# A change to a kernel

A Trainium2 kernel in raw Bass. Each change is traced through the code before it is run; then its result is given, and at the end why.

## The inputs

From the reference program:

~~~python
D_MODEL = 1024
BATCH = 1
SEQ = 1024
DEPTH = 1
CHUNK = 64
Q_BLOCK = 128
DIFF_HEADS = 4
DIFF_DH = 64
DIFF_QK_W = DIFF_HEADS * 2 * DIFF_DH
DIFF_V_W = DIFF_HEADS * 2 * DIFF_DH
GLA_HEADS = 4
GLA_DK = 64
GLA_DV = 128
GLA_QK_W = GLA_HEADS * GLA_DK
GLA_V_W = GLA_HEADS * GLA_DV
GLA_RANK = 16
GLA_GATE_NORM = 16.0
IN_WIDTHS = (DIFF_QK_W, DIFF_QK_W, DIFF_V_W,
             GLA_QK_W, GLA_QK_W, GLA_V_W, GLA_V_W, GLA_RANK,
             D_MODEL, D_MODEL)
IN_WIDTH = sum(IN_WIDTHS)
N_EXPERTS = 32
TOP_K = 4
D_FF = D_MODEL
SWIGLU_LIMIT = 7.0
SWIGLU_ALPHA = 1.702
MOE_BLOCK = 128
N_MOD = 6
EPS = 1e-6
kernel_name = 'hybrid_diffattn_gla_moe_block'
_drawn_inputs = setup_inputs
def setup_inputs(seed: int = 0) -> dict:
    key = jax.random.key(seed)
    ks = jax.random.split(key, 26)
    f32 = jnp.float32
    L, D, E, F = DEPTH, D_MODEL, N_EXPERTS, D_FF
    def nrm(k, shape, scale):
        return jax.random.normal(k, shape, f32) * scale
    return {
        'x': nrm(ks[0], (BATCH, SEQ, D), 1.0),
        'c': nrm(ks[1], (BATCH, D), 1.0),
        'w_ada': nrm(ks[2], (L, D, N_MOD * D), D ** -0.5),
        'b_ada': nrm(ks[3], (L, N_MOD * D), 0.02),
        'norm1_g': 1.0 + nrm(ks[4], (L, D), 0.1),
        'w_in': nrm(ks[5], (L, D, IN_WIDTH), D ** -0.5),
        'lambda_q1': nrm(ks[6], (L, DIFF_DH), 0.1),
        'lambda_k1': nrm(ks[7], (L, DIFF_DH), 0.1),
        'lambda_q2': nrm(ks[8], (L, DIFF_DH), 0.1),
        'lambda_k2': nrm(ks[9], (L, DIFF_DH), 0.1),
        'diff_norm_g': 1.0 + nrm(ks[10], (L, 2 * DIFF_DH), 0.1),
        'w_alpha_up': nrm(ks[11], (L, GLA_RANK, GLA_QK_W), GLA_RANK ** -0.5),
        'b_alpha': nrm(ks[12], (L, GLA_QK_W), 0.1),
        'gla_norm_g': 1.0 + nrm(ks[13], (L, GLA_DV), 0.1),
        'w_branch_diff': nrm(ks[14], (L, DIFF_V_W, D), DIFF_V_W ** -0.5),
        'w_branch_gla': nrm(ks[15], (L, GLA_V_W, D), GLA_V_W ** -0.5),
        'w_out': nrm(ks[16], (L, D, D), D ** -0.5),
        'norm2_g': 1.0 + nrm(ks[17], (L, D), 0.1),
        'w_router': nrm(ks[18], (L, D, E), D ** -0.5),
        'b_router': nrm(ks[19], (L, E), 0.01),
        'w_gate_up': nrm(ks[20], (L, E, D, 2 * F), D ** -0.5),
        'b_gate_up': nrm(ks[21], (L, E, 2 * F), 0.01),
        'w_down': nrm(ks[22], (L, E, F, D), F ** -0.5),
        'b_down': nrm(ks[23], (L, E, D), 0.01),
        'final_norm_g': 1.0 + nrm(ks[24], (D,), 0.1),
    }
def setup_inputs(seed=0):
    import zlib
    import numpy as np
    out = dict(_drawn_inputs(seed))
    spreads = {}
    factors = {'lambda_q1': 125.968,
     'lambda_k2': 142.472,
     'b_gate_up': 8.0,
     'b_down': 8.0,
     'lambda_k1': 5.047}
    for name, (base, spread) in spreads.items():
        noise = np.random.default_rng([zlib.crc32(name.encode()), seed]).standard_normal(out[name].shape)
        drawn = base * np.exp(spread * noise) if base else spread * noise
        out[name] = jnp.asarray(drawn.astype(out[name].dtype))
    for name, factor in factors.items():
        out[name] = (out[name] * factor).astype(out[name].dtype)
    return out
~~~

## The kernel

This version passes the check below. Parts that the changes do not touch are left out, as marked.

~~~python
import math
from contextlib import ExitStack
import concourse.bass as bass
from concourse import mybir
F32 = mybir.dt.float32
F32R = mybir.dt.float32r
I32 = mybir.dt.int32
U32 = mybir.dt.uint32
ALU = mybir.AluOpType
ACT = mybir.ActivationFunctionType
AX = mybir.AxisListType.X
P = 128
D = 1024
SEQ = 1024
KT = D // P
NT = SEQ // P
CHUNK = 64
HEADS = 4
DH = 64
DV = 128
RANK = 16
NE = 32
TOPK = 4
FF = 1024
# ... lines 25 to 30 left out
SLOTS = 2
# ... lines 32 to 47 left out
    def __init__(self, eng, sem, base=0):
        self.eng, self.sem, self.base, self.n = eng, sem, base, 0
# ... lines 50 to 63 left out
def phase_modulate(nc, m):
    sem, sb = m.sem, m.scoped
# ... lines 66 to 71 left out
    with ExitStack() as ctx:
# ... lines 73 to 102 left out
        kept = sem("m_kept")
# ... lines 104 to 137 left out
        def _(act):
# ... lines 139 to 146 left out
            for half in range(2):
# ... lines 148 to 154 left out
                act.activation(st[:, 1, ts], st[:, 0, ts], ACT.Sqrt, scale=1.0 / D, bias=m.eps[:, 0:1]).then_inc(root_done, 1)
            for k in range(KT):
                act.wait_ge(turned, k + 1)
                act.activation(vt[:, k], pt[:, k % TURNED], ACT.Copy).then_inc(kept, 1)
            def high(k):
# ... lines 160 to 163 left out
                act.activation(m.hTH[:, k], vt[:, k], ACT.Copy).then_inc(hi_done, 1)
            for k in range(KT):
# ... lines 166 to 168 left out
                if value_by_act(k):
                    act.wait_ge(kept, k + 1)
                    act.activation(vt[:, k], vt[:, k], ACT.Identity, scale=vec[:, 1, k:k + 1], bias=vec[:, 0, k:k + 1]).then_inc(v_act, 1)
# ... lines 172 to 175 left out
        def _(pool):
# ... lines 177 to 180 left out
            pool.memset(m.eps[:], EPS).then_inc(const_done, 1)
            pool.memset(one[:], 1.0).then_inc(const_done, 1)
        @block.vector
        def _(dve):
# ... lines 185 to 202 left out
            def normalise(half):
                ts = slice(half * NT // 2, (half + 1) * NT // 2)
                dve.wait_ge(root_done, half + 1)
                dve.reciprocal(st[:, 2, ts], st[:, 1, ts]).then_inc(inverse, 1)
# ... lines 207 to 218 left out
            def value(k):
                if not value_by_act(k):
                    dve.wait_ge(kept, k + 1)
# ... lines 222 to 242 left out
        def _(pe):
# ... lines 244 to 258 left out
            def turn(k):
                if k >= TURNED:
                    pe.wait_ge(kept, k - TURNED + 1)
# ... lines 262 to 287 left out
def phase_project(nc, m):
    sem, sb = m.sem, m.scoped
    with ExitStack() as ctx:
# ... lines 291 to 296 left out
        ones = sb(ctx, "ones_mod", [P, P], F32)
# ... lines 298 to 329 left out
        def _(sp):
# ... lines 331 to 335 left out
            sp.dma_start(m.mod[:], m.b_ada[:, 2 * D:5 * D].to_broadcast([P, 3 * D])).then_inc(bada_in, 16)
            sp.dma_start(m.gate2[:], m.b_ada[:, 5 * D:6 * D].to_broadcast([P, D])).then_inc(bada_in, 16)
            for q in range(CHUNKS):
                for x in range(UNITS):
# ... lines 340 to 343 left out
                    if u == PARTS:
                        sp.wait_ge(part_done, PARTS)
                        sp.dma_start(g2, m.norm2_g.to_broadcast([P, D])).then_inc(g2_in, 16)
# ... lines 347 to 355 left out
        def _(act):
            def piece(q, k):
                if k == 0 and q:
                    act.wait_ge(raw_in[q % 2], 16 * ((q + 1) // 2))
                act.activation(wH[:, q % 2, k], raw[:, q % 2, k], ACT.Copy).then_inc(hi, 1)
            for k in range(KT):
                piece(0, k)
            for q in range(CHUNKS):
                for x in range(UNITS):
# ... lines 365 to 373 left out
                    else:
                        if q == SWISH + 1 and x == 0:
                            act.wait_ge(evac, q * UNITS)
                        act.activation(outb[:, x % 4], ps[:, x % 4], ACT.Copy).then_inc(evac, 1)
        @block.vector
        def _(dve):
# ... lines 380 to 394 left out
            dve.memset(ones[:], 1.0).then_inc(ones_set, 1)
# ... lines 396 to 444 left out
def phase_attention(nc, m):
    sem, sb = m.sem, m.scoped
    G = 4
    with ExitStack() as ctx:
# ... lines 449 to 454 left out
        bias = sb(ctx, "a_bias", [P, 2, SEQ], F32)
# ... lines 456 to 464 left out
        kept = sb(ctx, "a_kept", [P, 2 * NT, DV], F32)
        nrm = sb(ctx, "a_nrm", [P, 3, 2 * NT], F32)
# ... lines 467 to 487 left out
        score = sem("a_score")
# ... lines 489 to 499 left out
        rstd = sem("a_rstd")
# ... lines 501 to 533 left out
        def _(sp):
            def lambdas():
                for j, w in enumerate((m.lambda_q1, m.lambda_k1, m.lambda_q2, m.lambda_k2)):
                    sp.dma_start(lam4[:, j], w.to_broadcast([P, DH])).then_inc(once_in, 16)
# ... lines 538 to 582 left out
        def _(pe):
            def score_of(i0, b, i):
# ... lines 585 to 589 left out
                for p in range(2):
# ... lines 591 to 594 left out
                    ins.then_inc(score, 1)
# ... lines 596 to 666 left out
        def _(dve):
# ... lines 668 to 671 left out
            for h in range(2):
                slope = 2.0 ** (-8.0 * (h + 1) / HEADS)
                dve.tensor_scalar(bias[:, h], dist, -slope * DH ** 0.5, None, ALU.mult).then_inc(bias_done, 1)
# ... lines 675 to 694 left out
            def body(i0):
                v = Count(dve, vec, start + PER * i0)
                def bias_of(b, i):
# ... lines 698 to 701 left out
                    for p in range(2):
                        wait_apart(dve, score, 2 * u + p + 1)
# ... lines 704 to 718 left out
                def keep(b, i):
                    u = of(b, i) + U * i0
                    dve.wait_ge(pv, u + U + 1)
                    dve.tensor_copy(kept[:, of(b, i)], pO[:, 0]).then_inc(kept_done, 1)
                def norm_of(g):
                    dve.wait_ge(rstd, i0 + 1)
                    dve.wait_ge(turned_o, U // G * i0 + g + 1)
                    units = slice(g * G, (g + 1) * G)
                    dve.tensor_tensor(on[:, g % 2], kept[:, units], nrm[:, 2, units].unsqueeze(2).to_broadcast([P, G, DV]), ALU.mult).then_inc(normed, 1)
# ... lines 728 to 767 left out
        def _(act):
            def gate_high(g):
# ... lines 770 to 772 left out
                act.activation(wH[:, g % 2].rearrange("p k n -> p (k n)"), raw[:].rearrange("p k n -> p (k n)"), ACT.Copy).then_inc(gate_hi, 1)
            def gate_evacuate(i0, k):
# ... lines 775 to 779 left out
                act.activation(outb[r], pG[r], ACT.Copy).then_inc(gate_out, 1)
# ... lines 781 to 787 left out
            def body(i0):
# ... lines 789 to 796 left out
                def copy_of(b, i):
# ... lines 798 to 800 left out
                    act.activation(aT[:, 0:(i + 1) * P], pT[:, 0:(i + 1) * P], ACT.Copy).then_inc(aT_done, 1)
                def square_of(b, i):
# ... lines 803 to 805 left out
                    act.activation(sq[:], kept[:, of(b, i)], ACT.Square, accum_out=nrm[:, 0, of(b, i):of(b, i) + 1]).then_inc(sumsq, 1)
                def high_of(g):
# ... lines 808 to 810 left out
                    act.activation(to, pQ[:].rearrange("p j n -> p (j n)"), ACT.Copy, scale=m.cols[:, 0:1]).then_inc(hi, 1)
                seq = [(b, i) for b in range(2) for i in range(NT)]
                for n in range(U + 1):
# ... lines 814 to 817 left out
                    if i0 == 0 and n == 0:
                        act.wait_ge(lam_done, 4)
                        act.activation(lam[:, 2:4], lam[:, 0:2], ACT.Exp).then_inc(lame_done, 1)
# ... lines 821 to 826 left out
                    if i0 == 0 and n == 1:
                        act.wait_ge(rank_in, 16)
                        act.activation(rank_hi[:], rank_raw[:], ACT.Copy).then_inc(rank_hi_done, 1)
                square_of(*seq[U - 1])
                act.wait_ge(sumsq, U * i0 + U + 1)
                act.activation(nrm[:, 1], nrm[:, 0], ACT.Ln, scale=1.0 / DV, bias=m.eps[:, 0:1]).then_inc(logd, 1)
                act.wait_ge(logd, i0 + 1)
                act.activation(nrm[:, 2], nrm[:, 1], ACT.Exp, scale=-0.5).then_inc(rstd, 1)
# ... lines 835 to 843 left out
def phase_gla(nc, m):
    sem, sb = m.sem, m.scoped
    HALF = NT // 2
    with ExitStack() as ctx:
# ... lines 848 to 870 left out
        kept = sb(ctx, "g_kept", [P, NT, HEADS, DV], F32)
# ... lines 872 to 902 left out
        rooted = sem("g_rooted")
# ... lines 904 to 917 left out
        def _(sp):
            sp.dma_start(lr[:], m.lrT[:, :]).then_inc(once_in, 16)
            sp.dma_start(wup[:], m.w_alpha_up[0]).then_inc(once_in, 16)
            sp.dma_start(bal[:], m.b_alpha.to_broadcast([P, 256])).then_inc(once_in, 16)
# ... lines 922 to 962 left out
        def _(pe):
# ... lines 964 to 980 left out
            def score(a, b):
                pe.wait_ge(qsT_done, a + 1)
                for h in range(HEADS):
                    r = slice((h % 2) * DH, (h % 2 + 1) * DH)
                    ins = pe.matmul(pA[:, h % 2, h // 2], qsT[r, b, 2 + h // 2], qsT[r, b, h // 2], start=True, stop=True)
                ins.then_inc(scores, 1)
# ... lines 987 to 1009 left out
            def step(a, ab, t, tb, more):
# ... lines 1011 to 1017 left out
                if a is not None:
                    score(a, ab)
# ... lines 1020 to 1032 left out
        def _(act):
            def softplus():
                for j in range(2):
                    half = slice(j * HALF, (j + 1) * HALF)
                    act.wait_ge(abs_done, j + 1)
                    act.activation(za[:, half], za[:, half], ACT.Exp, scale=-1.0).then_inc(exp_abs, 1)
                for j in range(2):
                    half = slice(j * HALF, (j + 1) * HALF)
                    act.wait_ge(exp_abs, j + 1)
                    act.activation(za[:, half], za[:, half], ACT.Ln, bias=1.0).then_inc(soft_done, 1)
            def decay_exps(a, b, reused):
                act.wait_ge(sums_done, a + 1)
                act.wait_ge(scaled_done, 3 * a + 1)
                act.activation(ex[:, 0], pG[:, 0], ACT.Exp)
                act.activation(ex[:, 1], pG[:, 0], ACT.Exp, scale=-1.0)
                act.activation(ex[:, 2], pG[:, 1], ACT.Exp)
                if reused:
                    act.wait_ge(state_done, 4 * a - 2)
                act.activation(dec[:, b], pz[:, 256:260], ACT.Exp).then_inc(exp_done, 1)
            def copy_turned(a, b):
                act.wait_ge(turned, a + 1)
                act.activation(qsT[:, b], pT[:], ACT.Copy).then_inc(qsT_done, 1)
# ... lines 1055 to 1058 left out
            def high(t):
                act.wait_ge(turned_o, t + 1)
                act.activation(m.gTH[:, :, t * P:(t + 1) * P], pQ[t % 2][:].rearrange("p a n -> p (a n)").rearrange("p (h n) -> p h n", h=HEADS),
                               ACT.Copy, scale=m.cols[:, 1:2]).then_inc(hi, 1)
# ... lines 1063 to 1074 left out
            act.activation(root[:], sums_of[:], ACT.Sqrt, scale=1.0 / DV, bias=m.eps[:, 0:1]).then_inc(rooted, 1)
# ... lines 1076 to 1078 left out
        def _(dve):
# ... lines 1080 to 1084 left out
            for j in range(2):
                half = slice(j * HALF, (j + 1) * HALF)
                dve.wait_ge(z_done, (j + 1) * HALF)
                dve.tensor_tensor(zb[:, half], pZ[j][:].rearrange("p a b n -> p (a b n)").rearrange("p (t n) -> p t n", t=HALF),
                                  bal[:].unsqueeze(1).to_broadcast([P, HALF, 256]), ALU.add).then_inc(z_biased, 1)
# ... lines 1090 to 1097 left out
            def scale(a, b):
# ... lines 1099 to 1112 left out
            def gate(t, b):
                dve.wait_ge(squared, t + 1)
                dve.wait_ge(v_in[b], 16 * (t - b) + 32)
                dve.tensor_tensor(kept[:, t].rearrange("p (b a) n -> p a b n", a=2), pO[:, :, 0:2],
                                  gr[:, b].rearrange("p (b a n) -> p a b n", b=2, a=2), ALU.mult).then_inc(gated, 1)
            def sum_squares(t, b):
                dve.reduce_sum(sums_of[:, t], sq[:, b], axis=AX).then_inc(summed, 1)
            def norm(t):
                if t >= 2:
                    dve.wait_ge(turned_o, t - 1)
                dve.tensor_tensor(on[:, t % 2], kept[:, t], root[:, t].unsqueeze(2).to_broadcast([P, HEADS, DV]), ALU.mult).then_inc(normed, 1)
# ... lines 1124 to 1129 left out
            def step(a, ab, t, tb, more):
                if a is not None:
                    scale(a, ab)
# ... lines 1133 to 1142 left out
            dve.wait_ge(rooted, 1)
            dve.reciprocal(root[:], root[:]).then_inc(inverse, 1)
# ... lines 1145 to 1153 left out
def phase_merge(nc, m):
    sem, sb = m.sem, m.scoped
    with ExitStack() as ctx:
# ... lines 1157 to 1189 left out
        def _(sp):
# ... lines 1191 to 1194 left out
            def gates(q, b):
                sp.wait_ge(lo, 2 * q + 2)
                for j in range(2):
                    sp.dma_start(gate[:, b, j], m.gatesT.rearrange("(j a) r n -> j (a r) n", j=2)[j, bass.ds(q * P, P), :]).then_inc(gate_in[b], 16)
# ... lines 1199 to 1202 left out
            with sp.Fori(0, KT // 2 - 1) as i:
                for b in range(2):
                    q = 2 * i + b
                    sp.wait_ge(wlo, q + 3)
                    load_branches(m, sp, b, bass.ds((q + 2) * P, P), raw_in[b])
# ... lines 1208 to 1210 left out
        def _(act):
            act.sem_inc(unit, 4)
            def weights(q, b):
                act.wait_ge(raw_in[b], 16 * (q - b) + 32)
                act.wait_ge(unit, 2 * q + 2)
                act.activation(wH[:, b].rearrange("p k n -> p (k n)"), raw[:, b].rearrange("p j k n -> p (j k n)"), ACT.Copy).then_inc(whi, 1)
            def rest(q, b):
                act.wait_ge(gate_in[b], 16 * (q - b) + 32)
                act.activation(gate[:, b], gate[:, b], ACT.Sigmoid).then_inc(gate_on, 1)
                for half in range(2):
                    u = 2 * q + half
                    act.wait_ge(summed, u + 1)
                    act.activation(m.mTH[:, bass.ds(q, 1), half * N:(half + 1) * N].rearrange("p a n -> p (a n)"), mg[:, half], ACT.Copy).then_inc(hi, 1)
            tiles_ahead(act, weights, rest)
        @block.vector
        def _(dve):
# ... lines 1227 to 1230 left out
            def rest(q, b):
                dve.wait_ge(gate_on, q + 1)
                for half in range(2):
# ... lines 1234 to 1241 left out
                    to = (slice(None), bass.ds(q, 1), cols)
# ... lines 1243 to 1259 left out
def routing_tiles(m, ctx, name, rank_ps=None):
    r, sb, sem = Memory(), m.scoped, m.sem
# ... lines 1262 to 1264 left out
    r.sh = sb(ctx, name + "_sh", [P, 2, TOPK], F32)
    r.tot = sb(ctx, name + "_tot", [P, 2, 1], F32)
    r.hot = sb(ctx, name + "_hot", [P, 2, TOPK, NE], F32)
    r.mask = sb(ctx, name + "_mask", [P, 2, NE], F32)
    r.rank = sb(ctx, name + "_rank", [P, NE], F32)
    r.at = sb(ctx, name + "_at", [P, TOPK, NE], F32)
    r.slot = sb(ctx, name + "_slot", [P, 2, TOPK], F32)
    r.slotu = m.slotu
# ... lines 1273 to 1278 left out
    r.masked = sem(name + "_masked")
    r.counted = sem(name + "_counted")
    r.weighed = sem(name + "_weighed")
# ... lines 1282 to 1288 stand in the diff
    return r
def select_experts(dve, v, m, r, t, n):
    b = t % 2
    logits = m.logits[:, t]
    v.step(dve.max(r.top[:, b], logits))
    v.step(dve.max_index(r.idx[:, b], r.top[:, b], logits))
    dve.tensor_scalar(r.sh[:, b], r.top[:, b, 0:TOPK], r.top[:, b, 0:1], None, ALU.subtract).then_inc(r.shifted, 1)
    v.step(dve.tensor_copy(r.idf[:, b], r.idx[:, b]))
    for k in range(TOPK):
# ... lines 1298 to 1311 left out
    v.step(dve.reduce_sum(r.tot[:, b], r.sh[:, b], axis=AX))
    v.step(dve.reciprocal(r.tot[:, b], r.tot[:, b]))
    w = m.entry[:, :, t, 2].bitcast(F32)
    dve.tensor_scalar(w, r.sh[:, b], r.tot[:, b], None, ALU.mult).then_inc(r.entered, 1)
def weigh_experts(dve, v, m, r, t, n):
    b = t % 2
    w = m.entry[:, :, t, 2].bitcast(F32)
# ... lines 1319 to 1322 left out
    for k in range(1, TOPK):
        ins = dve.scalar_tensor_tensor(out=r.wc[:, b], in0=r.hot[:, b, k], scalar=w[:, k:k + 1], in1=r.wc[:, b], op0=ALU.mult, op1=ALU.add)
        if k < TOPK - 1:
# ... lines 1326 to 1328 left out
def find_slots(dve, v, m, r, t, n):
    b = t % 2
    dve.wait_ge(r.ranked, n + 1)
    dve.tensor_copy(r.rank[:], r.rank_ps).then_inc(r.rank_kept, 1)
    dve.wait_ge(r.rank_kept, n + 1)
    for k in range(TOPK):
        v.inc(dve.tensor_tensor(r.at[:, k], r.hot[:, b, k], r.rank[:], ALU.mult))
# ... lines 1336 to 1343 stand in the diff
    dve.tensor_copy(m.wcT[:, t], r.ps[0:NE, 1]).then_inc(r.wc_kept, 1)
def rank_tokens(pe, m, r, t, n):
    b = t % 2
    pe.wait_ge(r.masked, n + 1)
    if n:
        pe.wait_ge(r.counted, n)
        pe.wait_ge(r.rank_kept, n)
    if t:
        pe.matmul(r.rank_ps, m.ones[:], m.so_far[:, t - 1], start=True, stop=False)
    pe.matmul(r.rank_ps, m.below[:], r.mask[:, b], start=(t == 0), stop=True).then_inc(r.ranked, 1)
# ... lines 1354 to 1358 left out
def list_tokens(pool, m, r, t, n):
    b = t % 2
    pool.wait_ge(r.slots, n + 1)
    pool.wait_ge(r.entered, n + 1)
    for k in range(TOPK):
# ... lines 1364 to 1369 stand in the diff
        more = sb(ctx, "wo_raw", [P, 4 - OUT_AHEAD, D], F32)
        raw = [m.wo_ahead[:, k] if k < OUT_AHEAD else more[:, k - OUT_AHEAD] for k in range(4)]
        wH = sb(ctx, "wo_hi", [P, KT, D], F32R)
# ... lines 1373 to 1378 left out
        nrm = sb(ctx, "o_nrm", [P, NT, 4], F32)
# ... lines 1380 to 1383 left out
        pL = m.psum(ctx, "pL4", [P, N])
        pads = sb(ctx, "o_pads", [P, NE * LIST // P // 2, LIST_WORDS], I32)
        eidi = sb(ctx, "o_eidi", [P, NE], I32)
# ... lines 1387 to 1393 stand in the diff
        zeroed = sem("o_zeroed")
        zero_out = sem("o_zero_out")
        once_in = sem("o_once_in")
        raw_in = [sem(f"o_raw_in{i}") for i in range(4)]
        x_in = [sem(f"o_x_in{i}") for i in range(2)]
        whi = sem("o_whi")
        wlo = sem("o_wlo")
        unit = sem("o_unit")
# ... lines 1402 to 1408 stand in the diff
        turned = sem("o_turned")
        h2T_done = sem("o_h2T_done")
        logit = sem("o_logit")
        logit_out = sem("o_logit_out")
# ... lines 1413 to 1415 left out
        def _(sp):
# ... lines 1417 to 1426 left out
            sp.dma_start(br[:], m.b_router.to_broadcast([P, NE])).then_inc(once_in, 16)
# ... lines 1428 to 1444 left out
        def _(act):
            for k in range(KT):
                act.wait_ge(raw_in[k % 4], 16 * (k // 4 + 1))
                act.activation(wH[:, k], raw[k % 4], ACT.Copy).then_inc(whi, 1)
            def turned_out(t):
# ... lines 1450 to 1452 left out
                act.activation(h2T[:], pT[:], ACT.Copy).then_inc(h2T_done, 1)
            def exponent(t):
                act.wait_ge(r.shifted, t + 1)
                act.activation(r.sh[:, t % 2], r.sh[:, t % 2], ACT.Exp).then_inc(r.exped, 1)
            for t in range(NT):
                if t:
                    turned_out(t - 1)
# ... lines 1460 to 1466 stand in the diff
        @block.gpsimd
        def _(pool):
            pool.memset(pads[:, :, 0], NO_ROW).then_inc(pad_set, 1)
# ... lines 1470 to 1473 left out
            for half in range(2):
                pool.dma_start(m.lists[0:NE * LIST, :].rearrange("(p h n) c -> p h n c", p=P, h=2)[:, half], pads[:]).then_inc(padded, 16)
            pool.dma_start(m.lists[NE * LIST:NE * LIST + P, :], pads[:, 0]).then_inc(padded, 16)
            c = Count(pool, pool_set)
            c.step(pool.iota(eidi[:], [[1, NE]], base=0, channel_multiplier=0))
            c.step(pool.iota(m.entry[:, :, :, 0], [[0, TOPK], [P, NT]], base=0, channel_multiplier=1))
            c.step(pool.iota(m.entry[:, :, :, 1], [[0, TOPK], [P, NT]], base=0, channel_multiplier=1))
            c.step(pool.memset(m.ones[:], 1.0))
            c.step(pool.memset(m.below[:], 1.0))
            c.step(pool.affine_select(out=m.below[:], in_=m.below[:], compare_op=ALU.is_gt, fill=0.0, base=0, pattern=[[1, P]], channel_multiplier=-1))
# ... lines 1484 to 1491 stand in the diff
            for k in range(KT):
                dve.wait_ge(whi, k + 1)
# ... lines 1494 to 1497 left out
            def logits(t):
                dve.wait_ge(logit, t + 1)
                dve.tensor_tensor(m.logits[:, t], pL[:, 0:NE], br[:], ALU.add).then_inc(logit_out, 1)
                dve.wait_ge(logit_out, t + 1)
            for t in range(NT):
# ... lines 1503 to 1505 left out
                if t >= 2:
                    dve.wait_ge(stored[b], 32 * (t // 2))
# ... lines 1508 to 1515 stand in the diff
                dve.tensor_tensor(h2[:, b], h2[:, b], m.mod[:, D:2 * D], ALU.add).then_inc(h2_done, 1)
                if t:
                    logits(t - 1)
                if t >= 2:
                    find_slots(dve, v, m, r, t - 2, t - 2)
                    keep_weights(dve, m, r, t - 2, t - 2)
# ... lines 1522 to 1530 stand in the diff
                if t >= 2:
                    pe.wait_ge(resid, t - 1)
# ... lines 1533 to 1576 stand in the diff
        rid = sb(ctx, "r_rid", [NE, ROWS], F32)
        ridi = sb(ctx, "r_ridi", [NE, ROWS], I32)
        pidi = sb(ctx, "r_pidi", [NE, 1], I32)
# ... lines 1580 to 1584 left out
        braw = sb(ctx, "r_braw", [P, FF], F32)
# ... lines 1586 to 1597 left out
        xg_set = sem("r_xg_set")
        bias_raw = sem("r_bias_raw")
        bias_up = sem("r_bias_up")
# ... lines 1601 to 1604 left out
        def _(sp):
            for j in range(4):
                sp.dma_start(braw[j * NE:(j + 1) * NE], m.b_gate_up[0, :, (j // 2) * FF:(j // 2 + 1) * FF]).then_inc(bias_raw, 16)
# ... lines 1608 to 1611 left out
            sp.wait_ge(bias_up, 1)
            for j in range(2):
                sp.dma_start(m.hidden_bias[:, j * FF:(j + 1) * FF], braw[2 * j * NE:(2 * j + 1) * NE]).then_inc(bias_kept, 16)
            sp.wait_ge(bias_kept, 32)
        @block.gpsimd
        def _(pool):
            c = Count(pool, pool_set)
            c.step(pool.iota(ridi[:], [[1, ROWS]], base=0, channel_multiplier=0))
# ... lines 1620 to 1633 stand in the diff
            pool.wait_ge(m.rows_in, 32)
            for s in range(SLOTS):
                gather_rows(pool, m, s)
        @block.scalar
# ... lines 1638 to 1643 stand in the diff
                act.wait_ge(m.gu_in[0][j // 2], 16)
                gu_high(act, m, 0, j)
        @block.tensor
        def _(pe):
            rank_tokens(pe, m, r, LAST, 0)
            pe.wait_ge(r.counted, 1)
            pe.matmul(pc[0:NE, 0:1], m.so_far[:, LAST], m.ones[:, 0:1], start=True, stop=True).then_inc(filled, 1)
            pe.wait_ge(cum_in, 1)
            pe.matmul(pw[0:NE, 0:2], m.below[0:NE, 0:NE], cnt[:, 2:4], start=True, stop=True)
            pe.matmul(pw[0:NE, 2:6], m.ones[0:NE, 0:NE], cnt[:, 2:6], start=True, stop=True).then_inc(cummed, 1)
            pe.wait_ge(rows_in, 1)
            for j in range(2):
                pe.matmul(ptab[0:1, j * ROWS:(j + 1) * ROWS], m.ones[0:NE, 0:1], rv[:, j], start=True, stop=True)
            pe.matmul(pe_of[:, 0:ROWS], m.ones[0:NE, :], rv[:, 0], start=True, stop=True).then_inc(rows_out, 1)
            turn_weights(pe, m, r, LAST, 0)
        @block.vector
        def _(dve):
# ... lines 1661 to 1668 stand in the diff
            v.step(dve.tensor_copy(rid[:], ridi[:]))
            v.step(dve.tensor_copy(pid[:], pidi[:]))
            dve.wait_ge(filled, 1)
# ... lines 1672 to 1722 left out
            weigh_experts(dve, v, m, r, LAST, 0)
            keep_weights(dve, m, r, LAST, 0)
# ... lines 1725 to 1728 left out
            for j in (1, 3):
                low = m.bias_hl[j * NE:(j + 1) * NE]
                v.inc(dve.tensor_tensor(low, braw[j * NE:(j + 1) * NE], low.bitcast(F32), ALU.subtract))
            v.wait()
def load_rows(m, pool, at):
    lower, upper = m.lists[bass.ds(at, GROUP), :], m.lists[bass.ds(at + SMALL_BLOCK, P), :]
    pool.dma_start(m.rows[0:SMALL_BLOCK], lower.rearrange("(s p) c -> p s c", p=P)[0:SMALL_BLOCK]).then_inc(m.rows_in, 16)
    pool.dma_start(m.rows[SMALL_BLOCK:P], upper.rearrange("(s p) c -> p s c", p=SMALL_BLOCK)).then_inc(m.rows_in, 16)
def gather_rows(pool, m, s):
    pool.indirect_dma_start(out=m.xg[:, s], out_offset=None, in_=m.h2[:, :],
                            in_offset=bass.IndirectOffsetOnAxis(ap=m.rows[:, s, 0:1].bitcast(U32), axis=0),
                            bounds_check=SEQ - 1, oob_is_err=False).then_inc(m.gathered[s], 16)
def load_gu(m, sp, e, c, b, half, done):
    k = slice(half * (KT // 2), (half + 1) * (KT // 2))
    src = m.w_gate_up[0][bass.ds(e, 1), c, half].rearrange("a p k g n -> p (a k g n)")
    sp.dma_start(m.gu_raw[:, b, k].rearrange("p k g n -> p (k g n)"), src).then_inc(done, 16)
def load_dn(m, sp, e, c, b, done):
    src = m.w_down[0][bass.ds(e, 1), c].rearrange("a p k n -> p (a k n)")
    sp.dma_start(m.dn_raw[:, b].rearrange("p k n -> p (k n)"), src).then_inc(done, 16)
def gu_high(act, m, b, j):
    act.activation(m.gu_hi[:, b, 2 * j:2 * j + 2], m.gu_raw[:, b, 2 * j:2 * j + 2].rearrange("p k g n -> p k (g n)"), ACT.Copy).then_inc(m.gu_hi_done, 1)
# ... lines 1750 to 1752 left out
def load_bias(m, sp, e, c, b, done):
    w = m.hidden_bias.rearrange("e (g n) -> e g n", g=2)
    sp.dma_start(m.gu_bias[:, b], w[bass.ds(e, 1), :, c * FC:(c + 1) * FC].to_broadcast([P, 2, FC])).then_inc(done, 16)
def phase_experts(nc, m):
    sem, sb = m.sem, m.scoped
    KD = FC // P
    QG = 4
    with ExitStack() as ctx:
        gu_raw, dn_raw, bias, pick = m.gu_raw, m.dn_raw, m.gu_bias, m.pick
# ... lines 1762 to 1764 left out
        xg, rows = m.xg, m.rows
        xT = sb(ctx, "e_xT", [P, SLOTS, KT, P], F32)
# ... lines 1767 to 1775 left out
        ys = sb(ctx, "e_y", [P, SLOTS, D], F32)
        warm = sb(ctx, "e_warm", [P, 1], F32)
        dest = sb(ctx, "e_dest", [P, 2, SLOTS, 2], I32)
        p_gu = m.psum(ctx, "e_pgu", [P, 2, 2, FC])
        p_dn = m.psum(ctx, "e_pdn", [P, SLOTS, D])
# ... lines 1781 to 1815 left out
        def entry(eng, r, j, top):
            return eng.value_load(m.table[0:1, bass.ds(r, 1), j:j + 1].rearrange("p a b -> p (a b)"), min_val=0, max_val=top)
        def expert_of(eng, r):
            return entry(eng, r, 0, NE - 1)
# ... lines 1820 to 1842 left out
        def kept(eng, value):
            return value if isinstance(value, int) else eng.snap(value)
        @block.sync
        def _(sp):
# ... lines 1847 to 1881 left out
            with sp.Fori(0, end) as r:
                U = sp.snap(entry(sp, r, 3, 4 * (MAX_ROUNDS * SLOTS)))
                two = entry(sp, r, 2, 1)
# ... lines 1885 to 1888 left out
            U = sp.snap(entry(sp, end, 3, 4 * (MAX_ROUNDS * SLOTS)))
            two = entry(sp, end, 2, 1)
# ... lines 1891 to 1896 left out
            sp.dma_start(m.c_gf, m.final_g.rearrange("(a d) -> a d", a=1).to_broadcast([P, D])).then_inc(once_in, 16)
# ... lines 1898 to 1908 left out
        def _(pool):
            def fetch(r):
                at = entry(pool, r, 1, NE * LIST - P)
# ... lines 1912 to 1914 left out
            def choose(r):
                for g in range(2):
                    rows_ = slice(g * 2 * NE, (g + 1) * 2 * NE)
                    pool.tensor_copy(pick[rows_, g], m.pick_of[rows_, bass.ds(r, 1)].to_broadcast([2 * NE, P])).then_inc(picked, 1)
            def add_rows(s, part, done):
                pool.indirect_dma_start(out=m.y_sum[:, :], out_offset=bass.IndirectOffsetOnAxis(ap=dest[0:part.stop - part.start, 0, s, 0:1].bitcast(U32), axis=0),
                                        in_=ys[part, s], in_offset=None, compute_op=ALU.add).then_inc(done, 16)
# ... lines 1922 to 1936 left out
            for s in range(SLOTS):
# ... lines 1938 to 1941 left out
            def body(r, U, two, first):
                B = kept(pool, U // 4)
# ... lines 1944 to 1951 left out
                for s in range(SLOTS):
# ... lines 1953 to 1971 left out
        def _(pe):
# ... lines 1973 to 1976 left out
            def turn_x(r, i):
# ... lines 1978 to 1981 left out
                for k in range(4):
                    kk = 4 * (i % 2) + k
                    ins = pe.transpose(p_xt[:, k * P:(k + 1) * P], xg[:, 1 - i // 2, kk * P:(kk + 1) * P], m.ident[:])
# ... lines 1985 to 2061 left out
        def _(act):
# ... lines 2063 to 2067 left out
            def dn_piece(r, c, j):
# ... lines 2069 to 2071 left out
                act.activation(dn_hi[:, b, j], dn_raw[:, b, j], ACT.Copy).then_inc(dn_hi_done, 1)
            def stage_x(r, i):
                count = 4 * r + i
                act.wait_ge(x_turned, count + 1)
                act.activation(xT[:, 1 - i // 2, 4 * (i % 2):4 * (i % 2) + 4].rearrange("p k n -> p (k n)"), p_xt[:], ACT.Copy).then_inc(xT_done, 1)
            def spill(n, parity):
                act.wait_ge(hidden, n + 3)
                act.wait_ge(with_bias, n + 1)
                act.activation(low[:], p_gu[BOTTOM, parity], ACT.Copy).then_inc(low_out, 1)
# ... lines 2081 to 2091 left out
            def high_x_of(half):
                k = slice(half * (KT // 2), (half + 1) * (KT // 2))
                act.activation(x_hi[:, k], xT[:, 0, k], ACT.Copy).then_inc(x_hi_done, 1)
# ... lines 2095 to 2097 left out
            def high_x1(r, turned=None):
                act.wait_ge(xT_done, turned or 4 * r + 3)
                act.activation(x_both[:, :, TOP], xT[:, 1, :, TOP], ACT.Copy).then_inc(x1_hi_done, 1)
            def high_a(n, s=0):
                act.wait_ge(a_turned, n + 1)
                act.wait_ge(dn_done, n + 2)
                if s:
                    at_ = p_at[:, 0:FC].rearrange("p (k n) -> p k n", n=P)
                    act.activation(a_hi[:, :, TOP], at_[:, :, TOP], ACT.Copy).then_inc(a_hi_done, 1)
                else:
                    act.activation(a_hi[:].rearrange("p k n -> p (k n)"), p_at[:, 0:FC], ACT.Copy).then_inc(a_hi_done, 1)
            def evacuate(n, s, done, count, kept):
# ... lines 2110 to 2112 left out
                act.wait_ge(dest_kept, kept)
                act.activation(ys[:, s], p_dn[:, s], ACT.Copy, scale=dest[:, 0, s, 1:2].bitcast(F32)).then_inc(y_out, 1)
# ... lines 2115 to 2117 left out
            for s in range(SLOTS):
                for half in range(2):
                    act.wait_ge(x_turned, 2 * s + half + 1)
                    act.activation(xT[:, s, 4 * half:4 * half + 4].rearrange("p k n -> p (k n)"), p_dn[:, s, half * N:(half + 1) * N], ACT.Copy).then_inc(xT_done, 1)
# ... lines 2122 to 2215 left out
        def _(dve):
# ... lines 2217 to 2224 left out
            def with_biases(n, c, parity, r):
                dve.wait_ge(hidden, n + 3)
                dve.wait_ge(bias_in[c % 2], r * 32 + (16 * (c // 2) + 32) if c % 2 else r * 16 + 32)
                dve.tensor_tensor(gb[:], p_gu[:, parity], bias[:, c % 2], ALU.add).then_inc(with_bias, 1)
# ... lines 2229 to 2325 left out
def phase_combine(nc, m):
    sem, sb = m.sem, m.scoped
    with ExitStack() as ctx:
# ... lines 2329 to 2333 left out
        nrm = sb(ctx, "c_nrm", [P, NT, 4], F32)
# ... lines 2335 to 2341 left out
        rooted = sem("c_rooted")
        rstd = sem("c_rstd")
# ... lines 2344 to 2365 left out
        def _(dve):
            def scale(t):
                b = t % 2
                dve.wait_ge(rooted, t + 1)
                dve.reciprocal(nrm[:, t, 2:3], nrm[:, t, 1:2]).then_inc(rstd, 1)
                dve.wait_ge(rstd, t + 1)
                if t >= 2:
                    dve.wait_ge(out_done[b], 16 * (t // 2))
                dve.scalar_tensor_tensor(out=res[:, b], in0=acc[:, b], scalar=nrm[:, t, 2:3], in1=gf, op0=ALU.mult, op1=ALU.mult).then_inc(done, 1)
            for t in range(NT):
# ... lines 2376 to 2385 left out
                if t:
                    scale(t - 1)
            scale(NT - 1)
        @block.scalar
        def _(act):
            for t in range(NT):
                b = t % 2
                act.wait_ge(x3, t + 1)
                act.activation(sq[:], acc[:, b], ACT.Square, accum_out=nrm[:, t, 0:1]).then_inc(sumsq, 1)
                act.wait_ge(sumsq, t + 1)
                act.activation(nrm[:, t, 1:2], nrm[:, t, 0:1], ACT.Sqrt, scale=1.0 / D, bias=m.eps[:, 0:1]).then_inc(rooted, 1)
# ... lines 2397 to 2400 left out
def build(nc, x, c, w_ada, b_ada, norm1_g, w_in, lambda_q1, lambda_k1, lambda_q2, lambda_k2, diff_norm_g, w_alpha_up, b_alpha,
          gla_norm_g, w_branch_diff, w_branch_gla, w_out, norm2_g, w_router, b_router, w_gate_up, b_gate_up, w_down, b_down,
          final_norm_g, out):
    with ExitStack() as ctx:
# ... lines 2405 to 2419 left out
        m.lists = dram("expert_lists", [NE * LIST + P, LIST_WORDS], I32)
        m.hidden_bias = dram("hidden_bias", [NE, 2 * FF])
        m.y_sum = dram("expert_sum", [SEQ + P, D])
        PASSED[:] = [nc.alloc_semaphore("passed")]
        phase_sems = []
        def sem(name):
            phase_sems.append(nc.alloc_semaphore(name))
            return phase_sems[-1]
        def end_phase():
            nc.clear_and_free_semaphores(phase_sems)
            phase_sems.clear()
            nc.all_engine_barrier()
        m.sem = sem
# ... lines 2433 to 2437 left out
        m.eps = sb("eps", [P, 1], F32)
# ... lines 2439 to 2445 left out
        with ExitStack() as merged:
# ... lines 2447 to 2474 left out
            def right(name, shape, dt):
                return routing.enter_context(nc.sbuf_tensor(name, shape, dt, side="right"))
            m.logits = right("logits", [P, NT, NE], F32)
# ... lines 2478 to 2483 stand in the diff
            phase_out(nc, m)
            end_phase()
        vectors.close()
        with ExitStack() as raw:
# ... lines 2488 to 2492 left out
            m.pick = m.scoped(raw, "picked_rows", [P, 2, P], F32R)
            m.xg = m.scoped(raw, "e_xg", [P, SLOTS, D], F32)
            m.rows = m.scoped(raw, "e_rows", [P, SLOTS, LIST_WORDS], I32)
            m.gu_hi = m.scoped(raw, "e_gu_hi", [P, 2, KT, 2 * FC], F32R)
            m.gu_lo = m.scoped(raw, "e_gu_lo", [P, 2, KT, 2 * FC], F32R)
            kept = [nc.alloc_semaphore(f"e_kept{i}") for i in range(12)]
            m.gu_in = [kept[0:2], kept[2:4]]
            m.dn_in = kept[4:6]
            m.gathered = kept[6:6 + SLOTS]
# ... lines 2502 to 2508 stand in the diff
            m.c_x2 = flat[:, 2 * D:4 * D].rearrange("p (t n) -> p t n", t=2)
            phase_experts(nc, m)
# ... lines 2511 to 2521 left out
def kernel(**inputs):
# ... lines 2523 to 2528 left out
    for name in _INS:
        a = _np.ascontiguousarray(laid_out(name, inputs[name]))
        arrays[f"in_{name}_dram"] = a
        args.append(nc.dram_tensor(f"in_{name}_dram", a.shape, _mybir.dt.from_np(a.dtype), kind="ExternalInput").ap())
    args.append(nc.dram_tensor("out_0_dram", (1, SEQ, D), _mybir.dt.float32, kind="ExternalOutput").ap())
# ... lines 2534 to 2536 left out
~~~

## The check

Each version is built for the chip and then run in the instruction-level simulator with its race detector on. The run must end, and the outputs must be finite and agree with the reference within bounds. A version can fail by a data race, a semaphore race, a deadlock, NaN or inf, wrong values, a read of memory that it has not written, or a refusal by the build. The simulator fills memory that was never written with NaN and refuses most reads of bytes that still belong to an earlier tile.

## Change 1, to the kernel above

~~~diff
--- before.py
+++ after.py
@@ -1282,7 +1282,7 @@
     r.entered = sem(name + "_entered")
     r.ranked = sem(name + "_ranked")
     r.slots = sem(name + "_slots")
-    r.listed = [sem(name + f"_listed{i}") for i in range(2)]
+    r.listed = m.listed
     r.wc_out = sem(name + "_wc_out")
     r.wc_kept = sem(name + "_wc_kept")
     r.rank_kept = sem(name + "_rank_kept")
@@ -1336,8 +1336,8 @@
     v.wait()
     v.step(dve.reduce_sum(r.slot[:, b], r.at[:], axis=AX))
     v.step(dve.scalar_tensor_tensor(out=r.slot[:, b], in0=r.idf[:, b, 0:TOPK], scalar=float(LIST), in1=r.slot[:, b], op0=ALU.mult, op1=ALU.add))
-    if n >= 2:
-        dve.wait_ge(r.listed[b], 16 * TOPK * (n // 2))
+    if t >= 2:
+        dve.wait_ge(r.listed[b], 16 * TOPK * (t // 2))
     dve.tensor_copy(r.slotu[:, b], r.slot[:, b]).then_inc(r.slots, 1)
 def keep_weights(dve, m, r, t, n):
     dve.wait_ge(r.wc_out, n + 1)
@@ -1364,6 +1364,7 @@
         pool.indirect_dma_start(out=m.lists[:, :], out_offset=bass.IndirectOffsetOnAxis(ap=r.slotu[:, b, k:k + 1], axis=0),
                                 in_=m.entry[:, k, t, :], in_offset=None).then_inc(r.listed[b], 16)
 OUT_AHEAD = 2
+TURN_H_K, LOGIT_K = 3, 6
 def phase_out(nc, m):
     sem, sb = m.sem, m.scoped
     with ExitStack() as ctx:
@@ -1387,7 +1388,7 @@
         r = routing_tiles(m, ctx, "o", pL[:, P:P + NE])
         zero = sb(ctx, "o_zero", [P, D // 4], F32)
         zeros = zero[:].unsqueeze(1).to_broadcast([P, 4, D // 4])
-        LISTED = NT - 2
+        LISTED = NT - 1
         pad_set = sem("o_pad_set")
         pool_set = sem("o_pool_set")
         padded = sem("o_padded")
@@ -1402,7 +1403,7 @@
         resid = sem("o_resid")
         added = sem("o_added")
         sumsq = sem("o_sumsq")
-        rooted = sem("o_rooted")
+        logged = sem("o_logged")
         rstd = sem("o_rstd")
         norm = sem("o_norm")
         h2_done = sem("o_h2_done")
@@ -1460,7 +1461,9 @@
                 act.wait_ge(added, t + 1)
                 act.activation(sq[:], x2[:, t % 2], ACT.Square, accum_out=nrm[:, t, 0:1]).then_inc(sumsq, 1)
                 act.wait_ge(sumsq, t + 1)
-                act.activation(nrm[:, t, 1:2], nrm[:, t, 0:1], ACT.Sqrt, scale=1.0 / D, bias=m.eps[:, 0:1]).then_inc(rooted, 1)
+                act.activation(nrm[:, t, 1:2], nrm[:, t, 0:1], ACT.Ln, scale=1.0 / D, bias=m.eps[:, 0:1]).then_inc(logged, 1)
+                act.wait_ge(logged, t + 1)
+                act.activation(nrm[:, t, 2:3], nrm[:, t, 1:2], ACT.Exp, scale=-0.5).then_inc(rstd, 1)
                 if t:
                     exponent(t - 1)
             turned_out(NT - 1)
@@ -1484,8 +1487,6 @@
             pool.wait_ge(padded, 48)
             for t in range(LISTED):
                 list_tokens(pool, m, r, t, t)
-            for b in range(2):
-                pool.wait_ge(r.listed[b], 16 * TOPK * ((LISTED + 1 - b) // 2))
         @block.vector
         def _(dve):
             v = Count(dve, r.vec)
@@ -1508,8 +1509,6 @@
                 dve.tensor_tensor(x2[:, b], ps[:, b], m.mod[:, 0:D], ALU.mult).then_inc(resid, 1)
                 dve.wait_ge(resid, t + 1)
                 dve.tensor_tensor(x2[:, b], x2[:, b], xt[:, b], ALU.add).then_inc(added, 1)
-                dve.wait_ge(rooted, t + 1)
-                dve.reciprocal(nrm[:, t, 2:3], nrm[:, t, 1:2]).then_inc(rstd, 1)
                 dve.wait_ge(rstd, t + 1)
                 dve.scalar_tensor_tensor(out=h2[:, b], in0=x2[:, b], scalar=nrm[:, t, 2:3], in1=m.mod[:, 2 * D:3 * D], op0=ALU.mult, op1=ALU.mult).then_inc(norm, 1)
                 dve.wait_ge(norm, t + 1)
@@ -1522,9 +1521,9 @@
                 if t:
                     select_experts(dve, v, m, r, t - 1, t - 1)
                     weigh_experts(dve, v, m, r, t - 1, t - 1)
-            logits(NT - 1)
             find_slots(dve, v, m, r, NT - 2, NT - 2)
             keep_weights(dve, m, r, NT - 2, NT - 2)
+            logits(NT - 1)
         @block.tensor
         def _(pe):
             def product(t):
@@ -1533,44 +1532,49 @@
                 rows = slice(t * P, (t + 1) * P)
                 order = [(half, k) for k in range(KT) for half in range(2)] if t == 0 else [(half, k) for half in range(2) for k in range(KT)]
                 for half, k in order:
+                    if t and (half, k) == (1, TURN_H_K):
+                        turn_h(t - 1)
+                    if t and (half, k) == (1, LOGIT_K):
+                        score(t - 1)
                     cols = slice(half * N, (half + 1) * N)
                     if t == 0 and half == 0:
                         pe.wait_ge(wlo, k + 1)
                     ins = three(pe, ps[:, t % 2, cols], (m.mTH[:, k, rows], m.mTL[:, k, rows]), (wH[:, k, cols], wL[:, k, cols]), k == 0, k == KT - 1)
                 ins.then_inc(unit, 1)
-            def route(t):
+            def turn_h(t):
                 pe.wait_ge(h2_done, t + 1)
                 if t:
                     pe.wait_ge(h2T_done, t)
-                    pe.wait_ge(logit_out, t)
                 else:
                     pe.wait_ge(pool_set, 6)
                 for k in range(KT):
                     ins = pe.transpose(pT[:, k * P:(k + 1) * P], h2[:, t % 2, k * P:(k + 1) * P], m.ident[:])
                 ins.then_inc(turned, 1)
+            def score(t):
                 if t:
-                    rank_tokens(pe, m, r, t - 1, t - 1)
+                    pe.wait_ge(logit_out, t)
                 pe.wait_ge(h2T_done, t + 1)
                 if t == 0:
                     pe.wait_ge(once_in, 32)
                 for k in range(KT):
                     ins = pe.matmul(pL[:, 0:NE], h2T[:, k * P:(k + 1) * P], wr[:, k], start=(k == 0), stop=(k == KT - 1))
                 ins.then_inc(logit, 1)
-            for t in range(NT + 1):
-                if t < NT:
-                    product(t)
-                if 2 <= t < NT:
+            for t in range(NT):
+                product(t)
+                if t >= 2:
                     turn_weights(pe, m, r, t - 2, t - 2)
-                if t:
-                    route(t - 1)
+                    rank_tokens(pe, m, r, t - 2, t - 2)
+            rank_tokens(pe, m, r, NT - 2, NT - 2)
             turn_weights(pe, m, r, NT - 2, NT - 2)
+            turn_h(NT - 1)
+            score(NT - 1)
 def phase_route(nc, m):
     sem, sb = m.sem, m.scoped
     ROWS = MAX_ROUNDS + 2
     PIECES = KT // 2
     with ExitStack() as ctx:
         r = routing_tiles(m, ctx, "r")
-        LAST, BEFORE = NT - 1, NT - 2
+        LAST = NT - 1
         cnt = sb(ctx, "r_cnt", [NE, 8], F32)
         cnti = sb(ctx, "r_cnti", [NE, 4], I32)
         cum = sb(ctx, "r_cum", [NE, 8], F32)
@@ -1620,14 +1624,10 @@
             c.step(pool.iota(pidi[:], [[0, 1]], base=0, channel_multiplier=1))
             c.step(pool.iota(pqi[:, 0:1], [[0, 1]], base=0, channel_multiplier=1))
             pool.dma_start(m.rows[0:1, 0, 0:1].bitcast(F32), m.h2[0:1, 0:1]).then_inc(m.scattered, 16)
-            for k in range(TOPK):
-                pool.indirect_dma_start(out=m.lists[:, :], out_offset=bass.IndirectOffsetOnAxis(ap=m.slotu[:, BEFORE % 2, k:k + 1], axis=0),
-                                        in_=m.entry[:, k, BEFORE, :], in_offset=None).then_inc(r.listed[BEFORE % 2], 16)
+            pool.memset(m.pick[:].bitcast(F32), 0.0)
             list_tokens(pool, m, r, LAST, 0)
-            pool.memset(m.pick[:].bitcast(F32), 0.0)
-            pool.memset(m.xg[:], 0.0).then_inc(xg_set, 1)
             for b in range(2):
-                pool.wait_ge(r.listed[b], 16 * TOPK)
+                pool.wait_ge(r.listed[b], 16 * TOPK * NT // 2)
             pool.wait_ge(m.scattered, 16)
             load_rows(m, pool, 0)
             pool.wait_ge(xg_set, 1)
@@ -1638,6 +1638,9 @@
         def _(act):
             act.wait_ge(r.shifted, 1)
             act.activation(r.sh[:, LAST % 2], r.sh[:, LAST % 2], ACT.Exp).then_inc(r.exped, 1)
+            act.activation(m.xg[:].rearrange("p s n -> p (s n)"), m.eps[:].to_broadcast([P, SLOTS * D]), ACT.Copy, scale=0.0).then_inc(xg_set, 1)
+            act.wait_ge(bias_raw, 64)
+            act.activation(braw[2 * NE:P], braw[2 * NE:P], ACT.Identity, bias=m.ones[2 * NE:P, 0:1]).then_inc(bias_up, 1)
             act.wait_ge(bias_up, 1)
             act.activation(m.bias_hl[:], braw[:], ACT.Copy).then_inc(bias_hi, 1)
             for j in range(PIECES):
@@ -1661,8 +1664,6 @@
             v = Count(dve, r.vec)
             select_experts(dve, v, m, r, LAST, 0)
             find_slots(dve, v, m, r, LAST, 0)
-            dve.wait_ge(bias_raw, 64)
-            dve.tensor_scalar(braw[2 * NE:P], braw[2 * NE:P], 1.0, None, ALU.add).then_inc(bias_up, 1)
             dve.wait_ge(pool_set, 3)
             v.step(dve.tensor_scalar(pqi[:, 1:2], pqi[:, 0:1], NE - 1, None, ALU.bitwise_and))
             v.step(dve.tensor_copy(pq[:], pqi[:, 1:2]))
@@ -2478,6 +2479,7 @@
             m.entry = right("list_entries", [P, TOPK, NT, LIST_WORDS], I32)
             m.eid = right("expert_ids", [P, NE], F32)
             m.slotu = right("slots", [P, 2, TOPK], U32)
+            m.listed = [nc.alloc_semaphore(f"listed{i}") for i in range(2)]
             m.so_far = right("tokens_so_far", [P, NT, NE], F32)
             m.below = right("below", [P, P], F32)
             m.ones = right("ones", [P, P], F32)
@@ -2502,7 +2504,7 @@
             m.rows_in, m.scattered, m.gu_hi_done, m.gu_lo_done = kept[8:12]
             phase_route(nc, m)
             end_phase()
-            phase_sems.extend(kept)
+            phase_sems.extend(kept + m.listed)
             routing.close()
             flat = m.gu_raw[:].rearrange("p b k g n -> p (b k g n)")
             m.c_bd, m.c_gf = flat[0:NE, 0:D], flat[:, D:2 * D]
~~~

### Trace

1. The hunks in order.
 - `routing_tiles`: `r.listed` becomes the shared pair `m.listed`.
 - `find_slots`: the guard counts by `t`.
 - `phase_out`: two constants are added; `LISTED` goes 6 to 7; `rooted` becomes `logged`.
 - ACT: Ln and Exp replace Sqrt and the DVE reciprocal in `nrm[:, t, 1:3]`.
 - Pool: its final waits on `listed` go.
 - DVE: `logits(7)` moves behind `find_slots(6)`.
 - PE: `route` splits into `turn_h` and `score` inside `product`, and `rank_tokens` moves. Banks touched: `ps`, `pT`, `pL`.
 - `phase_route`: the scatter of tile 6 is removed; the `xg` zeroing and the `braw` add move to ACT; the `listed` totals change.
 - `build`: `m.listed` is allocated, then freed with `kept`.

2. Counts of `listed`. One tile adds 4 * 16 = 64. In `phase_out`, tiles 0, 2, 4, 6 bring `listed[0]` to 256 and tiles 1, 3, 5 bring `listed[1]` to 192. `find_slots(2)` waits for 64 and `find_slots(6)` for 64 * 3 = 192, from tiles 0, 2, 4. Tile 6 cannot be scattered before `slots` reaches 7, so 192 is the full count then issued. In `phase_route`, `find_slots(LAST)` has t = 7 and waits `listed[1] >= 192`, exactly tiles 1, 3, 5. The final wait is 16 * 4 * 8 // 2 = 256 on both, and tile 7 supplies the last 64. No wait can be met by another DMA's partial count.

3. With Pool's final waits on `listed` gone, do the last scatters lose a buffer or a count? They read `m.slotu` and `m.entry`, both `right` allocations of `routing`, closed only after `phase_route`. The route phase writes `entry[:, :, 7, 2]`, not tile 6, and writes `slotu[:, 1]` after the 192 wait. `m.listed` is outside `phase_sems` until after `phase_route`, whose Pool waits for 256 have by then collected every increment. Closed.

4. Does list 6 have its inputs in `phase_out`? `list_tokens(6)` waits `slots >= 7` and `entered >= 7`. The last DVE trip, t = 7, runs `select_experts(6)`, and `find_slots(6)` follows it. Both reach 7.

5. The norm. Square increments `sumsq`, Ln waits for it and increments `logged`, Exp waits for that and increments `rstd`. DVE waits `rstd >= t + 1` before reading `nrm[:, t, 2:3]`. exp(-0.5 ln(mean + eps)) is the reciprocal root, and the attention phase computes its norm likewise. The wait also implies that Square has finished reading `x2`. Closed.

6. PE order by hand: product 0; product 1 with turn 0 and score 0; product 2 with turn 1 and score 1, then `turn_weights(0)`, rank 0; a middle trip, product 4 with turn 3 and score 3, then weights 2, rank 2; product 7 with turn 6 and score 6, weights 5, rank 5; then rank 6, weights 6, turn 7, score 7. Can it stall? In product 4, `turn_h(3)` needs `h2_done >= 4`, from DVE trip 3, which needs product 3. DVE trip 3 next needs score 2 (in product 3), rank 1 and weights 1 (behind product 3). ACT trip 3 does `turned_out(2)` from product 3, then its norm, then `exponent(2)`, which DVE's select 2 needs. At the end, rank 6 needs select 6 in trip 7 and `rank_kept >= 6` from find 5; DVE then gets rank 6, weights 6 and finally score 7. No cycle.

7. Buffer reuse. `h2[:, b]` in DVE trip t was read by `turn_h(t - 2)` inside product t-1, and trip t consumes product t. `h2T` is rewritten only after turn t, which on PE stands behind score t-1; the Trainium skill's TensorE page says that matmuls complete in program order. `mask[b]` is rewritten by select t-1, after find t-3 has waited for rank t-3. `wc[b]` is guarded the same way by keep t-3. All close.

8. The open `ps` group. `turn_h` and `score` sit inside the half 1 accumulation, but write `pT` and `pL`. The PSUM page clears bits per bank and quadrant, so the `ps` partial sum survives. `rank_ps` is `pL[:, P:P + NE]`, in the bank of the logits, but its group and the score group are never open together.

9. Does that shared bank bring a PE write beside a DVE read? Previously rank t-1 followed `logit_out >= t`. Now rank t-2 follows score t-1 with waits on `masked`, `counted` and `rank_kept` only, none of them for `logits(t - 1)`. So rank 2 writes columns 128 to 159 while `logits(3)` may still have to read columns 0 to 31. The bytes are disjoint, the bank is one, and no printed semaphore orders the pair. The waits of `turn_weights` are left out.

10. Can they meet in time? DVE trip 4 first consumes product 4, does the residual multiply and add over 1024 columns, waits for ACT's Square, Ln and Exp, then makes two more passes, and only then reads logits 3. Rank 2 is issued right behind product 4 and its waits were met in trip 3. It ends microseconds before the read.

11. The reverse pair: score 3 writes while find 1 copies `rank_ps` in DVE trip 3. Score 3 waits `logit_out >= 3`, and the copy comes right after that. Score 3 also needs `h2_done(3)`, eight transposes and an ACT copy of 1024 columns, about a microsecond by the ScalarE page; the DVE copy is 32 columns. Score 7 against find 6 has the same gap: eight transposes and an ACT copy. These pairs stay apart by duration, not by a semaphore. The PSUM page makes simultaneous access the error, while advising a semaphore per bank; a checker that demanded an ordering per bank would refuse this.

12. `phase_route` on ACT. The `xg` write is Copy of `m.eps` broadcast with scale 0.0, giving finite zeros over 2048 columns, and Pool waits `xg_set >= 1` before gathering. The `braw` add waits for 64 = 4 * 16, uses `m.ones[64:128, 0:1]` as bias on the same partitions, and precedes `bias_up`, for which both SP and ACT wait. `m.ones` was set in `phase_out`. DVE's wait before its later read of `braw` is in left-out lines. The `pick` memset has no increment of its own; its next printed user lies behind `end_phase` and the all-engine barrier. Logits of tile 7 are written before the all-engine barrier behind `phase_out` and read after it.

13. Weighing. Counts, lifetimes and the cycle test close. The riskiest new access is rank t-2 in the bank that `logits(t - 1)` reads: disjoint bytes, separated by the residual and norm work between product t and `pL[:, 0:NE]`, though by no semaphore. A pass is forecast with that doubt kept; the alternative is a bank conflict reported as a data race.

Verdict before the run: it passes the check (chance of passing: 62 in 100).

### Result

The version failed with a data race.

~~~text
PsumBankConflict: PSUM bank conflict (core 0): DVE READ(pL4) and the earlier PE WRITE(pL4) both use PSUM bank 6, partitions 0-31, and nothing orders them: the earlier instruction is PE instruction #3363 and engine DVE is only synchronized with PE instructions through #3361.
Prior Instruction I-7486 :  PE Matmult wait:S[o_masked]>=1 out=[dt.float32@pL4_set+128:[[512, 128], [1, 32]]] in=[dt.float32@o_mask_set:[[64, 128], [1, 32]], dt.float32@below_set:[[128, 128], [1, 128]]] start_tensor_calc=True stop_tensor_calc=True tile_size=(128, 128) tile_position=(0, 0)  update:S[o_ranked]++1
Current Instruction I-6900 : DVE TensorTensor wait:S[o_logit]>=2 out=[dt.float32@logits_set+32:[[256, 128], [1, 32]]] in=[dt.float32@pL4_set:[[512, 128], [1, 32]], dt.float32@o_br_set:[[32, 128], [1, 32]]] op=AluOpType.add  update:S[o_logit_out]++1
~~~

## Trying a fix

Step 9 found this pair: DVE's I-6900 is `logits(1)`, waiting only for `logit >= 2`; PE's #3363 is rank 0. `logits(t)` must wait for `ranked >= t`. Step 11's reverse pair needs `rank_kept` before each score; making PE await the logits would undo the moved rank.

~~~diff
--- before.py
+++ after.py
@@ -1499,4 +1499,6 @@
             def logits(t):
                 dve.wait_ge(logit, t + 1)
+                if t:
+                    dve.wait_ge(r.ranked, t)
                 dve.tensor_tensor(m.logits[:, t], pL[:, 0:NE], br[:], ALU.add).then_inc(logit_out, 1)
                 dve.wait_ge(logit_out, t + 1)
@@ -1554,4 +1556,6 @@
                 if t:
                     pe.wait_ge(logit_out, t)
+                if t >= 2:
+                    pe.wait_ge(r.rank_kept, t - 1)
                 pe.wait_ge(h2T_done, t + 1)
                 if t == 0:
@@ -1568,4 +1572,5 @@
             turn_weights(pe, m, r, NT - 2, NT - 2)
             turn_h(NT - 1)
+            pe.wait_ge(r.rank_kept, NT - 1)
             score(NT - 1)
 def phase_route(nc, m):
~~~

Each read of `pL` now follows the last rank, and each score follows the last `rank_ps` copy. Rank t-1 needs only select t-1 and find t-2, both before `logits(t)`; score t needs find t-2, whose rank precedes product t+1. Score 7 waits for 7, which find 6 supplies before `logits(7)`. No cycle appears. The left-out waits of `turn_weights`, and faults hidden behind this early stop, keep some doubt. Chance of passing: 82 in 100.

The patched version passed the check.

The pass confirms the patch as a whole, in the simulator and not on a chip. The `ranked` wait cures the reported fault and keeps the moved rank. "needs `rank_kept` before each score" is false: only score 7 lacked that order, so the wait inside `score` is redundant. No hunk ran alone. "needs only select t-1 and find t-2" omits PE's order: ranks 0 to 5 also stand behind their `turn_weights`.

## Why change 1 failed

The deciding rule comes from the message, "nothing orders them", and from the PSUM page: guard by bank × quadrant, not by address. The old `route` waited for `logit_out`, ranked tile t - 1 and then scored tile t, so the score's increment covered the rank. On a chip, actual overlap would raise `PSUM_COLLISION`. The DVE passes before the read make overlap unlikely, but nothing in the failing version forbids it.

The trace in hindsight. Step 9 found the fault: "The bytes are disjoint, the bank is one, and no printed semaphore orders the pair". Step 10 then dismissed it with "It ends microseconds before the read", assuming that elapsed time counts as order. The race detector asks for a chain of semaphores, and the PSUM page's rule, cited in step 11, asks for the same.

Step 11 is also wrong about score 3 and find 1. `h2T_done >= 4` comes from ACT after `exponent(2)`, which waits for `shifted >= 3`. DVE issues that increment in `select_experts`, after `find_slots` for tile 1 has waited for its own copy. That pair is therefore ordered by semaphores.

Score 7 against find 6 is different, because find 6 stands behind the last select. Before change 1, `logits(7)` stood in front of find 6 and waited for score 7, which put the copy after the score. Change 1 moved it behind, and no printed wait of the failing version orders that pair. It is likely a second conflict that the run never reached; in the patched version `pe.wait_ge(r.rank_kept, NT - 1)` orders it.

To carry over. When a change moves matmuls whose PSUM bank another engine also reads or writes, follow a semaphore chain for every pair of accesses by two engines that share the bank and a 32-partition quadrant, even at disjoint columns, and never close a pair by how long the work between them takes.
